# A change to a kernel

A Trainium2 kernel in raw Bass. Each change is traced through the code before it is run; then its result is given, and at the end why.

## The inputs

From the reference program:

~~~python
D_MODEL = 2048
BATCH = 1
SEQ = 256
DEPTH = 1
ALPHA = (2.0 * DEPTH) ** 0.25
BETA = (8.0 * DEPTH) ** -0.25
LN_EPS = 1e-5
RMS_EPS = 1e-5
SSD_D_INNER = 2 * D_MODEL
SSD_HEAD_DIM = 64
SSD_N_HEADS = SSD_D_INNER // SSD_HEAD_DIM
SSD_N_GROUPS = 8
SSD_HEADS_PER_GROUP = SSD_N_HEADS // SSD_N_GROUPS
SSD_D_STATE = 128
SSD_CONV_W = 4
SSD_CONV_DIM = SSD_D_INNER + 2 * SSD_N_GROUPS * SSD_D_STATE
SSD_CHUNK = 128
GLA_N_HEADS = 4
GLA_D_KEY = D_MODEL // 2
GLA_D_VALUE = D_MODEL
GLA_HEAD_K = GLA_D_KEY // GLA_N_HEADS
GLA_HEAD_V = GLA_D_VALUE // GLA_N_HEADS
GLA_GATE_RANK = 16
GLA_GATE_NORMALIZER = 16.0
GLA_CHUNK = 64
D_FF = 4 * D_MODEL
IN_SPLIT_SIZES = (SSD_D_INNER, SSD_CONV_DIM, SSD_N_HEADS, GLA_D_KEY, GLA_D_KEY, GLA_D_VALUE, GLA_D_VALUE, GLA_GATE_RANK, D_MODEL, D_MODEL)
D_IN_PROJ = SSD_D_INNER + SSD_CONV_DIM + SSD_N_HEADS + 2 * GLA_D_KEY + 2 * GLA_D_VALUE + GLA_GATE_RANK + 2 * D_MODEL
_first_inputs = first_inputs
DEPTH_2 = 2
GRID_W = 64
def setup_inputs(seed=0):
    out = dict(first_inputs(seed))
    for name, value in second_inputs(seed + 1).items():
        if name != "x":
            out[name + "_2"] = value
    return out
def setup_inputs(seed=0):
    import zlib
    import numpy as np
    out = dict(_drawn_inputs(seed))
    spreads = {}
    factors = {'norm_pre_2': 4.485,
     'norm_post_2': 6.879,
     'a_q_norm_2': 8.0,
     'a_k_norm_2': 8.0,
     'b_q_norm_2': 8.0,
     'b_kv_norm_2': 8.0,
     'c_rpb_2': 8.0}
    for name, (base, spread) in spreads.items():
        noise = np.random.default_rng([zlib.crc32(name.encode()), seed]).standard_normal(out[name].shape)
        drawn = base * np.exp(spread * noise) if base else spread * noise
        out[name] = __import__('jax').numpy.asarray(drawn.astype(out[name].dtype))
    for name, factor in factors.items():
        out[name] = (out[name] * factor).astype(out[name].dtype)
    return out
~~~

## The kernel

This version passes the check below. Parts that the changes do not touch are left out, as marked.

~~~python
from contextlib import ExitStack
import numpy as np
import concourse.bass as bass
import concourse.mybir as mybir
F32 = mybir.dt.float32
F32R = mybir.dt.float32r
ALU = mybir.AluOpType
ACT = mybir.ActivationFunctionType
AX = mybir.AxisListType.X
P = 128
S = 256
NT = S // P
D = 2048
KT = D // P
QK = 2
BLK = 512
NB = D // BLK
RAW_RING = 4
SPLIT_RING = 8
AHEAD = 4
DRAIN, STORE = 3, 5
LEAD = 6
SSD_FIRST, SSD_PACE = 54, 26
GLA_PACE = 26
SSD_IN = 2 * D
SSD_G, SSD_HG, SSD_P, SSD_N = 8, 8, 64, 128
# ... lines 27 to 33 stand in the diff
COL_Z = 0
COL_XBC = SSD_IN
COL_BC = COL_XBC + SSD_IN
COL_DT = COL_XBC + SSD_IN + 2 * SSD_G * SSD_N
COL_Q = COL_DT + SSD_H
COL_K = COL_Q + GLA_H * GLA_K
COL_V = COL_K + GLA_H * GLA_K
COL_G = COL_V + D
COL_GK = COL_G + D
COL_GATE = COL_GK + GLA_R
N_IN = COL_GATE + 2 * D
LAYERS = 2
HD = 128
A_H, A_KV, B_H, C_H = 8, 2, 4, 4
B_QL, B_KVL, B_ROPE = 512, 256, 64
GRID = 64
ROWS = S // GRID
WIN_R, WIN_C = 8, 16
UNIT_H = 4
UW = UNIT_H * HD
QW = HD + B_ROPE
# ... lines 55 to 61 left out
C2_BG = C2_KR + B_ROPE
# ... lines 63 to 94 left out
        key = key if isinstance(key, tuple) else (key,)
# ... lines 96 to 104 left out
class Block:
    def __init__(self, number, first, weight, x0, kts, n, kind, info, every):
        self.number, self.first, self.weight, self.x0, self.kts, self.n = number, first, weight, x0, kts, n
# ... lines 108 to 111 left out
        self.last = first + self.pieces - 1
        self.order, self.tiles = list(range(self.pieces)), None
        self.before, self.ends, self.flush = [], False, False
# ... lines 115 to 165 left out
def rows(ap):
    return ap.rearrange("(t p) n -> p t n", p=P)
def row_of(w, n):
    return w.rearrange("(a n) -> a n", a=1).partition_broadcast(P)
def tokens(t):
    return slice(t * P, (t + 1) * P)
# ... lines 172 to 177 left out
def schedule(i):
    blocks, sides = [], []
    def block(weight, x0, kts, n, kind, *info, every=2):
        first = blocks[-1].last + 1 if blocks else 0
        blocks.append(Block(len(blocks), first, weight, x0, kts, n, kind, info, every))
        return blocks[-1]
    def beside(b, name, *info, at=None):
        sides.append((b.first + (b.every - 1 if at is None else at), name, info))
# ... lines 186 to 205 left out
    into(COL_BC).before = [("start",)]
# ... lines 207 to 216 left out
    for j in range(2 * NB):
# ... lines 218 to 226 left out
    for h in range(NB):
# ... lines 228 to 232 left out
    for j in range(NB):
# ... lines 234 to 237 left out
    for j in range(NB):
        b = block(weight_at(i["w_out"][0], j * BLK, BLK), KT, KT, BLK, "sum", ("mix",), j, True)
    edge_of(0, [b])
    w_down = i["w_down"][0]
    for f in range(FF // D):
        for j in range(NB):
            b = block(weight_at(i["w_up"][0], f * D + j * BLK, BLK), 0, KT, BLK, "hidden", f, j)
# ... lines 245 to 247 left out
        for j in range(NB):
            b = block(weight_at(w_down[f * D:(f + 1) * D], j * BLK, BLK), KT, KT, BLK, "sum", ("down", f), j, True)
# ... lines 250 to 252 left out
    for l in range(LAYERS):
# ... lines 254 to 256 left out
        b = block(weight_at(w_in2, C2_CKV, B_KVL + B_ROPE), 0, KT, B_KVL + B_ROPE, "latent_in", 1, l, every=1)
        edge_into(1 + l, b)
        begin = b.first
# ... lines 260 to 281 left out
        first = A_H + B_H
        for j in range(NB):
            b = block(weight_at(i["w_out_2"][l][:first * P], j * BLK, BLK), KT, first, BLK, "sum",
                      ("heads", l), j, False, every=1)
        b.ends = True
        for j in range(NB):
            b = block(weight_at(i["w_out_2"][l][first * P:], j * BLK, BLK), KT + first, KT - first, BLK, "sum",
                      ("rest", l), j, True)
# ... lines 290 to 293 left out
    sides.sort(key=lambda one: one[0])
    return blocks, sides
def emit(nc, ctx, values, i, out):
    tallies = []
    def tally(name, step=1):
        tallies.append(Tally(nc, ctx, name, values, step))
        return tallies[-1]
# ... lines 301 to 315 left out
    ident = sb("ident", [P, P])
# ... lines 317 to 335 left out
    }
    proj, proj2 = rows(dram["proj"]), rows(dram["proj2"])
    gated = rows(scratch("gated", [S, D]))
    heads_y = rows(scratch("heads_y", [S, SSD_IN]))
    heads_o = rows(scratch("heads_o", [S, D]))
    skew = scratch("skew", [C_H * DR, GRID, P])
    decays = scratch("decays", [NT * SSD_H, P])
    blocks, sides = schedule(i)
    places = [(b, q) for b in blocks for q in range(b.pieces)]
    landed = [tally(f"raw{n}_landed", 16) for n in range(RAW_RING)]
    split_hi = tally("split_hi")
    split_lo = tally("split_lo")
    summed = tally("summed")
    drain_act = tally("drain_act")
    drain_dve = tally("drain_dve")
    stored = [tally(f"stored{n}", 16) for n in range(2)]
    branch_out = [tally(f"branch{n}_out", 16) for n in range(2)]
    load = [tally(f"load{n}", 16) for n in range(4)]
# ... lines 354 to 359 stand in the diff
    out_done = tally("out_done", 16)
    start = stage("start")
    shared = stage("shared", "pe act dve pool")
    ssd = stage("ssd")
    turned = stage("turned")
    gla = stage("gla")
    merge = stage("merge")
    total_up = stage("total", "act dve")
    edge = stage("edge")
    tail = tally("tail")
    hidden = stage("hidden", "pe act dve")
    unit = stage("unit")
    post = stage("post", "act dve")
    def both_landed(b):
        return [sent_off(c) for n in range(2) for c in [last_store(b, n)] if c is not None]
    def sent_off(c):
        return (branch_out if c.kind == "ssd_branch" else stored)[c.half][c.number]
    def last_store(b, half):
# ... lines 378 to 381 left out
    def drained_by(b):
        if b.kind == "shared_in":
            return drain_act[b.number]
        return drain_dve[b.number] if b.own is None else edge.dve["sum", b.own, b.info[1], NT - 1]
# ... lines 386 to 389 left out
    xin = room(NT, D)
# ... lines 391 to 424 left out
    assert room.at <= 3 * D
    room = Room(3 * D)
# ... lines 427 to 433 left out
    total = room(NT, D)
    ln_g, ln_b = room(D), room(D)
    stats, mean_var = room(NT, 6 * NB), room(NT, 2)
# ... lines 437 to 442 left out
    pre_gs = [room(D)]
    junk = drained[:, :, :, :].rearrange("p a t n -> p (a t n)")
    room = Room(NT * D)
    small = room(6, 8)
    kr = room(NT, B_ROPE)
    work2 = room.at
    room = Room(NT * D)
    xr, post_g, sq2, root = room(NT, D), room(D), room(NT, NB), room(2, 1)
    pre_gs.append(room(D))
# ... lines 452 to 454 left out
    tok_of = lambda c: slice(c * GLA_C, (c + 1) * GLA_C)
    part_of = lambda c: slice((c % 2) * GLA_C, (c % 2 + 1) * GLA_C)
# ... lines 457 to 475 left out
    class LatentUnit:
        def __init__(self):
            room = Room(work2)
            self.q, self.kv, self.kr = room(NT, B_H * QW), room(NT, B_H * 2 * HD), room(NT, B_ROPE)
            self.cos, self.sin = room(NT, B_ROPE), room(NT, B_ROPE)
            self.qt, self.kt, self.pt = room(B_H, S), room(B_H, S), room(UNIT_H, S)
            self.qpe, self.kpe = room(B_H, S), room(1, S)
            self.tmp = room(B_H, B_ROPE)
            self.gate = room(NT, UW)
            self.probs = [four(self.q), four(self.qt)]
    class Neighbour:
        def __init__(self):
            room = Room(work2)
            self.q, self.k, self.v, self.gate = room(NT, UW), room(NT, UW), room(NT, UW), room(NT, UW)
            self.qt, self.kt, self.pt = room(C_H, S), room(C_H, S), room(UNIT_H, S)
            self.bias, self.mask = room(NT, C_H * S), room(NT, S)
            self.probs = [four(self.q), four(self.k)]
    ga, la, lu, nu = Grouped(), Latents(), LatentUnit(), Neighbour()
    def tensor():
        pe = nc.tensor
        def turn(b, source, n=4):
            for k in range(n):
# ... lines 498 to 503 stand in the diff
                if k >= 4:
                    pe.wait_ge(*start.dve["lo", k - 4])
                turn(4 + k % 4, xin[:, t, n * BLK:(n + 1) * BLK]).then_inc(*start.pe("turned", k))
        def at_start():
            pe.wait_ge(*start.dve["zeros"])
            for _ in range(WARM):
                pe.matmul(bank[7][:, 0:P], drained[:, 1, 0, 0:P], drained[:, 1, 0, 0:P], start=True, stop=True)
            turn_input(0)
            yield
        def shared_columns(b, q):
            p = b.first + q
            r = p % SPLIT_RING
            pe.wait_ge(*split_lo[p])
            o = bank[2 * b.half][0:b.n, 0:S]
            for k in range(b.per):
                xk = b.tile(q, k)
                a, z_ = q == 0 and k == 0, q == b.pieces - 1 and k == b.per - 1
                pe.matmul(o, w_lo[:, r, k, 0:b.n], x_hi[:, xk, :], start=a, stop=False)
                pe.matmul(o, w_hi[:, r, k, 0:b.n], x_hi[:, xk, :], start=False, stop=False)
                op = pe.matmul(o, w_hi[:, r, k, 0:b.n], x_lo[:, xk, :], start=False, stop=z_)
            op.then_inc(*summed(p))
        def ssd_shared():
            yield 5
            pe.wait_ge(*drain_act[start_of["shared_in",].number])
            for t in range(NT):
                op = pe.transpose(bank[6][:, t * SSD_H:(t + 1) * SSD_H], drained[0:SSD_H, 1, 0, tokens(t)],
                                  ident[0:SSD_H, 0:SSD_H])
# ... lines 531 to 541 left out
            pe.transpose(bank[6][:, 0:P], flat(tab[:, CS:CS + 2, :]), ident[:, :]).then_inc(*shared.pe("cst"))
        def ssd_group(g):
# ... lines 544 to 551 left out
            for n in (2, 0, 1):
                for c in (2 * n, 2 * n + 1):
                    for t in range(NT):
                        op = pe.transpose(bank[CONV_BANK[n]][:, (c % 2) * S + t * P:(c % 2) * S + (t + 1) * P],
                                          uin[:, t, c * P:(c + 1) * P], ident[:, :])
# ... lines 557 to 562 left out
            pe.transpose(bank[4][:, S:S + P], cv[:, 4, 0:P], ident[:, :]).then_inc(*ssd.pe("bt", g))
            yield SSD_STEP["x"]
            pe.wait_ge(*ssd.act["conv", g, 3])
            for t in range(NT):
                for c in range(4):
                    op = pe.transpose(bank[5 + t][:, c * P:(c + 1) * P], cv[:, c, tokens(t)], ident[:, :])
# ... lines 569 to 597 left out
        def gla_head(h):
# ... lines 599 to 613 left out
            for src, b, name in ((g_q, 5, "q"), (g_k, 6, "k")):
                for kk in range(2):
                    for t in range(NT):
                        op = pe.transpose(bank[b][:, kk * S + t * P:kk * S + (t + 1) * P],
                                          src[:, t, kk * P:(kk + 1) * P], ident[:, :])
# ... lines 619 to 651 left out
        def turn_heads_o():
            for n in range(NB):
# ... lines 654 to 677 left out
        def turn_heads(key, source, banks, width, heads):
            for hh in range(heads):
                for t in range(NT):
                    op = pe.transpose(bank[banks[hh // 2]][0:width, (hh % 2) * S + t * P:(hh % 2) * S + (t + 1) * P],
                                      source(hh, t), ident[:, :])
            op.then_inc(*unit.pe(*key))
        def attend(key, at, parts, value, probs, pt, gate):
# ... lines 685 to 692 left out
            def turn_probs(t):
                pe.wait_ge(*unit.act["exp", *key, t, 3])
                for hh in range(UNIT_H):
                    for kt in range(NT):
                        at = ((hh % 2) * NT + kt) * P
                        op = pe.transpose(bank[4 + hh // 2][:, at:at + P], probs[t][:, hh, kt * P:(kt + 1) * P],
                                          ident[:, :])
# ... lines 700 to 717 left out
            for t in range(NT):
                pe.wait_ge(*unit.dve["gated", *key, t])
                turn(6 + t, gate[:, t, :]).then_inc(*unit.pe("turned_out", *key, t))
        def grouped(l, u):
            key = (l, "a", u)
            yield UNIT_STEP["turn"]
            pe.wait_ge(*unit.dve["q", *key])
            turn_heads(("q", *key), lambda h, t: ga.q[:, t, h * HD:(h + 1) * HD], (4, 5), HD, UNIT_H)
            pe.wait_ge(*unit.dve["k", *key])
            turn_heads(("k", *key), lambda h, t: ga.k[:, t, :], (6,), HD, 1)
            yield from attend(key, UNIT_STEP["scores"], [(lambda h: ga.qt[:, h, :], lambda h: ga.kt[:, 0, :])],
                              lambda h, kt: ga.v[:, kt, :], ga.probs, ga.pt, ga.gate)
        def latent_unit(l):
            key = (l, "b", 0)
            yield UNIT_STEP["turn2"]
            pe.wait_ge(*unit.dve["k", *key])
            turn_heads(("q", *key), lambda h, t: lu.q[:, t, h * QW:h * QW + HD], (4, 5), HD, B_H)
            turn_heads(("kpe", *key), lambda h, t: kr[:, t, :], (6,), B_ROPE, 1)
            yield UNIT_STEP["turn"]
# ... lines 737 to 745 stand in the diff
            yield UNIT_STEP["turn2"]
            pe.wait_ge(*load[0]["unit", *key])
            turn_heads(("q", *key), lambda h, t: nu.q[:, t, h * HD:(h + 1) * HD], (4, 5), HD, C_H)
            turn_heads(("k", *key), lambda h, t: nu.k[:, t, h * HD:(h + 1) * HD], (6, 7), HD, C_H)
            yield from attend(key, UNIT_STEP["scores"], [(lambda h: nu.qt[:, h, :], lambda h: nu.kt[:, h, :])],
                              lambda h, kt: nu.v[:, kt, h * HD:(h + 1) * HD], nu.probs, nu.pt, nu.gate)
        stages = {"start": at_start, "shared": ssd_shared, "ssd": ssd_group, "lower": turned_lower,
                  "gla_begin": nothing, "gla": gla_head, "heads_o": turn_heads_o, "sum_begins": nothing,
                  "edge": nothing, "skew": nothing, "latents": latents, "grouped": grouped,
                  "latent_unit": latent_unit, "neighbour": neighbour, "post_begins": nothing}
        def result(b):
            if b.kind == "gla_branch":
                j = b.info[0]
                for t in range(NT):
                    if j:
                        pe.wait_ge(*merge.dve["lo", j - 1, t])
                    pe.wait_ge(*merge.dve["merged", j, t])
                    turn(6 + t, merged[:, b.half, t, :]).then_inc(*merge.pe("turned", j, t))
            if b.kind == "hidden":
                f, j = b.info
                for t in range(NT):
                    if f or j:
                        pe.wait_ge(*hidden.dve["lo", *((f, j - 1) if j else (f - 1, NB - 1)), t])
                    pe.wait_ge(*drain_dve[b.number])
                    turn(6 + t, hid[:, b.half, t, :]).then_inc(*hidden.pe("turned", f, j, t))
        def factor_ready(b, q, ts):
# ... lines 772 to 777 left out
            if b.kind == "sum" and b.info[1] == 0 and q % 2 == 0:
# ... lines 779 to 783 left out
                if what[0] == "heads":
                    pe.wait_ge(*unit.dve["out_lo", what[1], *(("a", 0), ("a", 1), ("b", 0))[k], 1])
                if what[0] == "rest":
                    pe.wait_ge(*unit.dve["out_lo", what[1], "c", 0, 1])
# ... lines 788 to 797 left out
        def stream():
            beside = Beside(stages, sides)
            for b, q, ts in in_turn(blocks):
                p = b.first + q
# ... lines 802 to 830 left out
                op.then_inc(*summed(p))
                if b.number == 0 and q < NB - 1:
# ... lines 833 to 842 left out
    def scalar():
        act = nc.scalar
        A = act.activation
        def convert(p):
            b, q = places[p]
            act.wait_ge(*landed[p % RAW_RING][p])
            if p >= SPLIT_RING:
                act.wait_ge(*summed[p - SPLIT_RING])
            A(w_hi[:, p % SPLIT_RING, 0:b.per, 0:b.n], raw[:, p % RAW_RING, 0:b.per, 0:b.n], ACT.Copy).then_inc(
                *split_hi(p))
        def high(b, x0, t, n=4):
            full = bank[b][:, 0:n * P].rearrange("p (k n) -> p k n", k=n)
            return A(x_hi[:, x0:x0 + n, tokens(t)], full, ACT.Copy)
        def all_stored(b):
            for s in both_landed(b):
                act.wait_ge(*s)
        def root_of(st, key, ap):
            act.wait_ge(*st.dve[("recip", *key)])
            A(ap, ap, ACT.Sqrt).then_inc(*st.act("root", *key))
        def log1p_exp(st, key, to, e, u):
            act.wait_ge(*st.dve[("abs", *key)])
            A(e, e, ACT.Exp, scale=-1.0).then_inc(*st.act("exp", *key))
# ... lines 865 to 875 stand in the diff
                act.wait_ge(*start.pe["turned", k])
                high(4 + k % 4, 4 * (k // 2), k % 2).then_inc(*start.act("hi", k))
            yield
        def ssd_shared():
            yield 2
            act.dma_start(tri, i["causal"]).then_inc(*load[0]("tri"))
            act.dma_start(dt_bias, row_of(i["ssd_dt_bias"][0], SSD_H)).then_inc(*load[0]("dt_bias"))
            act.dma_start(alog, row_of(i["ssd_A_log"][0], SSD_H)).then_inc(*load[0]("alog"))
            act.dma_start(tab[:, DD, :], row_of(i["ssd_D"][0], SSD_H)).then_inc(*load[0]("shared"))
            yield 9
            log1p_exp(shared, (), flat(tab[:, DT:DT + 2, :]), flat(t_b), flat(t_c))
            act.wait_ge(*load[0]["shared"])
            A(alog, alog, ACT.Exp).then_inc(*shared.act("a"))
            yield 14
            act.wait_ge(*shared.dve["cs"])
            A(flat(tab[:, EC:EC + 2, :]), flat(tab[:, CS:CS + 2, :]), ACT.Exp).then_inc(*shared.act("ec"))
            act.wait_ge(*shared.dve["left"])
            A(alog, alog, ACT.Exp).then_inc(*shared.act("left"))
# ... lines 894 to 898 left out
        def ssd_group(g):
            if g == 0:
                all_stored(start_of["dram", "proj", COL_XBC])
                act.wait_ge(*side_out["decays"])
            else:
                all_stored(start_of["dram", "proj", COL_XBC + g * BLK])
# ... lines 905 to 922 left out
            for n in (2, 0, 1):
# ... lines 924 to 930 left out
                for c in (2 * n, 2 * n + 1):
                    A(cv[:, c, :], ut[:, c, 0:S], ACT.Copy, scale=cw[:, c, 0:1]).then_inc(*ssd.act("first", g, c))
# ... lines 933 to 950 left out
            all_stored(start_of["dram", "proj", COL_Z + g * BLK])
# ... lines 952 to 954 left out
            act.dma_start(nw, row_of(i["ssd_norm_w"][0][g * CH:(g + 1) * CH], CH)).then_inc(*load[1]("ssd", g))
# ... lines 956 to 979 left out
        def turned_lower():
# ... lines 981 to 987 left out
            all_stored(start_of["dram", "proj", COL_GATE])
            gate_of(s_gate, s_grow, 0, 0)
            end = start_of["ssd_branch", 0].first
            for n in range(4):
                for t in range(NT):
# ... lines 993 to 995 left out
                    if t == 0:
                        act.wait_ge(*summed[end - KT // QK + 2 * n + 1])
# ... lines 998 to 1001 left out
        def gla_begin():
# ... lines 1003 to 1013 left out
            act.dma_start(gnw, row_of(i["gla_norm_w"][0], GLA_V)).then_inc(*load[2]("low"))
            yield
        def gla_head(h):
# ... lines 1017 to 1019 left out
            all_stored(start_of["dram", "proj", COL_G])
# ... lines 1021 to 1030 left out
            all_stored(start_of["dram", "proj", COL_G + h * BLK])
# ... lines 1032 to 1036 left out
            for c in (0, 2, 1):
                for kk in range(2):
                    at = slice(kk * S + c * GLA_C, kk * S + (c + 1) * GLA_C)
# ... lines 1040 to 1062 left out
        def turn_heads_o():
# ... lines 1064 to 1066 left out
            for n in range(NB):
                act.dma_start(total[:, :, n * BLK:(n + 1) * BLK], heads_o[:, :, n * BLK:(n + 1) * BLK]).then_inc(
                    *load[n]("heads_o", n))
            begin = start_of["ssd_branch", NB - 1].first
            for n in range(NB):
                for t in range(NT):
# ... lines 1073 to 1075 left out
                    act.wait_ge(*summed[begin + 2 * n + 1])
                    high(4 + k % 4, 4 * n, t).then_inc(*merge.act("o_hi", k))
        def gate_of(gate, grow, j, which):
            at = COL_GATE + which * D + j * BLK
            act.dma_start(gate, proj[:, :, at:at + BLK]).then_inc(*mix_in[which](j))
            act.dma_start(grow, row_of(i["gate_bias"][0, which][j * BLK:(j + 1) * BLK], BLK)).then_inc(
# ... lines 1082 to 1086 left out
        def others(j):
            if j:
                act.wait_ge(*merge.dve["merged", j - 1, NT - 1])
            all_stored(start_of["ssd_branch", j])
            act.dma_start(other, gated[:, :, j * BLK:(j + 1) * BLK]).then_inc(*other_in(j))
            gate_of(m_gate, m_grow, j, 1)
        def sum_begins(n):
            if n == 0:
# ... lines 1095 to 1097 left out
                for t in range(NT):
                    act.dma_start(total[:, t, :], rows(i["x"][0])[:, t, :]).then_inc(*load[1]("total"))
# ... lines 1100 to 1107 left out
            act.dma_start(ln_g, row_of(i[rows_of[0]][0], D)).then_inc(*load[1]("ln", n))
            yield
            yield
            if n == 0:
                act.wait_ge(*drain_dve[start_of["ssd_branch", NB - 1].number])
            act.dma_start(ln_b, row_of(i[rows_of[1]][0], D)).then_inc(*load[1]("ln", n))
# ... lines 1114 to 1119 left out
            if n == 1:
                act.dma_start(pre_gs[0], row_of(i["norm_pre_2"][0], D)).then_inc(*load[2]("pre", 0))
        def edge_stage(n):
            def squares(t):
                l = n - 2
                for j in (NB - 2, NB - 1):
                    act.wait_ge(*edge.dve["sum", n, j, t])
                    act.wait_ge(*post.act.now)
                    A(junk[:, t * BLK:(t + 1) * BLK], total[:, t, j * BLK:(j + 1) * BLK], ACT.Square,
                      accum_out=sq2[:, t, j:j + 1]).then_inc(*post.act("square", l, j, t))
# ... lines 1130 to 1133 left out
            def send(t, chunk):
                act.wait_ge(*edge.dve["y", n, chunk])
                act.dma_start(rows(out[0])[:, t, :], total[:, t, :]).then_inc(*out_done(n - 1, t))
# ... lines 1137 to 1140 left out
            A(spare, ident[:, 0:1], ACT.Sqrt).then_inc(*edge.act("ready", n))
# ... lines 1142 to 1149 left out
            if n == 3:
                for m, (c, t) in enumerate(CHUNKS):
                    act.wait_ge(*edge.dve["y", n, m])
                    cols = slice(c * BLK, (c + 1) * BLK)
                    act.dma_start(rows(out[0])[:, t, cols], total[:, t, cols]).then_inc(*out_done(n - 1, m))
# ... lines 1155 to 1184 left out
        def latents(l):
            act.dma_start(la.gq, row_of(i["b_q_norm_2"][l], B_QL)).then_inc(*load[0]("latents", l))
            act.dma_start(la.gkv, row_of(i["b_kv_norm_2"][l], B_KVL)).then_inc(*load[0]("latents", l))
# ... lines 1188 to 1211 left out
        def attend(key, at, probs, pt, scale, of_bias, gate, gate_col, x0):
# ... lines 1213 to 1239 left out
            for t in range(NT):
                act.wait_ge(*unit.pe["turned_out", *key, t])
                high(6 + t, x0, t).then_inc(*unit.act("out_hi", *key, t))
        def fetch_gate(key, gate, col):
            all_stored(start_of["dram", "proj2", col // BLK * BLK if col < C2_CQ else col, key[0]])
            act.dma_start(gate, proj2[:, :, col:col + UW]).then_inc(*gate_in(*key))
        def grouped(l, u):
            key = (l, "a", u)
            if u:
                act.wait_ge(*unit.pe["turned_out", l, "a", u - 1, NT - 1])
                act.wait_ge(*unit.dve["out_lo", l, "a", u - 1, NT - 1])
# ... lines 1251 to 1255 left out
            all_stored(start_of["dram", "proj2", C2_AK, l])
            all_stored(start_of["dram", "proj2", at, l])
# ... lines 1258 to 1260 left out
            if u == 0:
                act.dma_start(ga.gq, row_of(i["a_q_norm_2"][l], HD)).then_inc(*load[0]("unit", *key))
                act.dma_start(ga.gk, row_of(i["a_k_norm_2"][l], HD)).then_inc(*load[0]("unit", *key))
                act.dma_start(ga.cos, rows(i["cos128"])).then_inc(*load[0]("unit", *key))
                act.dma_start(ga.sin, rows(i["sin128"])).then_inc(*load[0]("unit", *key))
# ... lines 1266 to 1273 left out
        def latent_unit(l):
            key = (l, "b", 0)
            act.wait_ge(*unit.pe["turned_out", l, "a", 1, NT - 1])
            act.wait_ge(*unit.dve["out_lo", l, "a", 1, NT - 1])
            lat = rows(dram["latent"])
            for n in range(4):
                all_stored(start_of["dram", "latent", n * BLK, l])
            act.dma_start(lu.q, lat[:, :, 0:B_H * QW]).then_inc(*load[0]("unit", *key))
            act.dma_start(lu.kv, lat[:, :, 2 * BLK:4 * BLK]).then_inc(*load[0]("unit", *key))
            act.dma_start(lu.cos, rows(i["cos64"])).then_inc(*load[0]("unit", *key))
            act.dma_start(lu.sin, rows(i["sin64"])).then_inc(*load[0]("unit", *key))
            yield UNIT_STEP["turn2"]
            out_of_banks(("q", *key), lu.qt, (4, 5), HD)
            out_of_banks(("kpe", *key), lu.kpe, (6,), B_ROPE)
            yield UNIT_STEP["turn"]
            out_of_banks(("qpe", *key), lu.qpe, (4, 5), B_ROPE)
            out_of_banks(("k", *key), lu.kt, (6, 7), HD)
            yield from attend(key, UNIT_STEP["scores"], lu.probs, lu.pt, QW ** -0.5, False, lu.gate, C2_BG, KT + A_H)
        def neighbour(l):
            key = (l, "c", 0)
            act.wait_ge(*unit.pe["turned_out", l, "b", 0, NT - 1])
            act.wait_ge(*unit.dve["out_lo", l, "b", 0, NT - 1])
            for to, at in ((nu.q, C2_Q), (nu.k, C2_K), (nu.v, C2_V)):
                all_stored(start_of["dram", "proj2", at, l])
                act.dma_start(to, proj2[:, :, at:at + UW]).then_inc(*load[0]("unit", *key))
            yield UNIT_STEP["turn2"]
            out_of_banks(("q", *key), nu.qt, (4, 5), HD)
            out_of_banks(("k", *key), nu.kt, (6, 7), HD)
# ... lines 1302 to 1315 stand in the diff
                  "edge": edge_stage, "skew": make_skew, "latents": latents, "grouped": grouped,
                  "latent_unit": latent_unit, "neighbour": neighbour, "post_begins": post_begins}
        def scaled(b):
            if b.kind == "latent_in" or b.info[0] == "proj2":
                act.wait_ge(*edge.act["root", 1 + b.info[-1], "hs"])
                return {"scale": hs[:, 0, :]}
            return {}
        def result(b):
            before = store_before(b)
            if b.kind == "shared_in":
                act.wait_ge(*summed[b.last])
                A(drained[0:b.n, b.half, 0, 0:S], bank[2 * b.half][0:b.n, 0:S], ACT.Copy).then_inc(
                    *drain_act(b.number))
            if b.kind == "dram":
                act.wait_ge(*summed[b.last])
                if before:
                    act.wait_ge(*sent_off(before))
                    if before.kind == "shared_in":
# ... lines 1334 to 1336 left out
            if b.kind == "latent_in":
                n, l = b.info
                act.wait_ge(*summed[b.last])
# ... lines 1340 to 1346 left out
            if b.kind == "gla_branch":
                j = b.info[0]
                sigmoid(m_gate, 1, j)
                for t in range(NT):
                    act.wait_ge(*merge.pe["turned", j, t])
                    if j == 0 and t == 0:
                        act.wait_ge(*summed[start_of["gla_branch", 0].first - 1])
                    high(6 + t, KT + 4 * j, t).then_inc(*merge.act("hi", j, t))
                if j + 1 < NB:
                    others(j + 1)
            if b.kind == "hidden":
                f, j = b.info
                if j == 0:
                    act.wait_ge(*summed[start_of["hidden", f, 0].first - 1])
# ... lines 1361 to 1363 left out
            if b.kind == "sum":
                what, j, _ = b.info
                if what[0] == "rest":
                    act.wait_ge(*drain_dve[b.number])
                    for t in range(NT):
                        if j or t:
                            act.wait_ge(*post.act.now)
                        A(junk[:, t * BLK:(t + 1) * BLK], total[:, t, j * BLK:(j + 1) * BLK], ACT.Square,
                          accum_out=sq2[:, t, j:j + 1]).then_inc(*post.act("square", what[1], j, t))
        def store(b):
            if b.kind == "ssd_branch":
# ... lines 1375 to 1378 left out
                if h + 1 < NB:
                    gate_of(s_gate, s_grow, h + 1, 0)
        def stream():
            beside = Beside(stages, sides)
            for b in blocks:
# ... lines 1384 to 1386 left out
                for q in range(b.pieces):
                    p = b.first + q
# ... lines 1389 to 1401 left out
        act.wait_ge(*out_done.now)
        for t in branch_out + [side_out]:
            act.wait_ge(*t.now)
    def vector():
# ... lines 1406 to 1463 left out
        def ssd_group(g):
# ... lines 1465 to 1474 left out
            def conv(tiles):
                for c in tiles:
                    dve.wait_ge(*ssd.act["first", g, c])
# ... lines 1478 to 1564 left out
        def gla_head(h):
# ... lines 1566 to 1579 left out
            STT(flat(e2), flat(e3), -1.0, flat(e2), ALU.add, ALU.subtract).then_inc(*gla.dve("rest", h))
# ... lines 1581 to 1634 left out
        def turn_heads_o():
            for n in range(NB):
# ... lines 1637 to 1645 left out
        def edge_stage(n):
            ends = [b for b in blocks if b.own == n]
            def sums(t):
                for b in ends:
                    what, j, _ = b.info
                    dve.wait_ge(*(summed[b.last] if t else tail[b.number]))
                    dve.wait_ge(*drain_dve.now)
                    some = total[:, t, j * BLK:(j + 1) * BLK]
                    TT(some, bank[2 * b.half + t][:, :], some, ALU.add).then_inc(*edge.dve("sum", n, j, t))
                dve.wait_ge(*edge.dve.now)
                if n < 2:
                    dve.bn_stats(stats[:, t, 6 * (NB - 1):], some).then_inc(*edge.dve("stats", n, t))
                    dve.wait_ge(*edge.dve.now)
                    dve.bn_aggr(mean_var[:, t, :], stats[:, t, :]).then_inc(*edge.dve("mean", n, t))
                    dve.wait_ge(*edge.dve.now)
                    r = mean_var[:, t, 1:2]
                    root_of(edge, (n, t), r, r, 1, 1e-5)
                else:
                    for j in (NB - 2, NB - 1):
                        times_gain(n - 2, j, (t,))
                    dve.tensor_reduce(root[:, t, :], sq2[:, t, :], AX, ALU.add).then_inc(*edge.dve("squares", n, t))
                    dve.wait_ge(*edge.dve.now)
                    root_of(edge, (n, t), root[:, t, :], root[:, t, :], D, 1e-6)
                    dve.wait_ge(*post.dve.now)
                dve.wait_ge(*edge.act["root", n, t])
            def chunk(m):
                c, t = CHUNKS[m]
                cols = slice(c * BLK, (c + 1) * BLK)
                some = total[:, t, cols]
                if n < 2:
                    STT(some, some, mean_var[:, t, 0:1], ln_g[:, cols], ALU.subtract, ALU.mult).then_inc(
                        *edge.dve("centred", n, m))
# ... lines 1678 to 1684 stand in the diff
                    dve.wait_ge(*load[2]["pre", n - 1])
                    if m >= HN_RING:
                        dve.wait_ge(*edge.pe["turned", n, m - HN_RING])
                    dve.wait_ge(*edge.dve.now)
                    TT(hns[n - 1][:, m % HN_RING, :], some, pre_gs[n - 1][:, cols], ALU.mult).then_inc(
                        *edge.dve("chunk", n, m))
            def low(m):
                c, t = CHUNKS[m]
                dve.wait_ge(*edge.act["hi", n, m])
                lower(4 + m % 4, 4 * c, t).then_inc(*edge.dve("lo", n, m))
            if n >= 2:
                times_gain(n - 2, NB - 3)
            sums(0)
            chunk(0)
            chunk(1)
            if n == 3:
                chunk(4)
                chunk(6)
# ... lines 1703 to 1724 left out
            if n:
# ... lines 1726 to 1729 left out
                root_of(edge, (n, "hs"), both, both, D, 1e-6)
# ... lines 1731 to 1780 left out
        def attend(key, at, probs, scale, bias, gate, x0):
# ... lines 1782 to 1823 left out
            for t in range(NT):
                dve.wait_ge(*unit.act["out_hi", *key, t])
                lower(6 + t, x0, t).then_inc(*unit.dve("out_lo", *key, t))
# ... lines 1827 to 1834 left out
            root_of(unit, (*key, "q"), rq, rq, 1, HD * 1e-6)
            yield UNIT_STEP["norm"] + 1
            if u == 0:
                with_gain(l, "q", ga.gq)
                with_gain(l, "k", ga.gk)
            dve.wait_ge(*unit.act["root", *key, "k"])
            TT(ga.k, ga.k, wide(rk.unsqueeze(2), [P, NT, HD]), ALU.mult).then_inc(*unit.dve("scaled", *key, "k"))
            dve.wait_ge(*unit.dve.now)
            for t in range(NT):
                yield UNIT_STEP["norm"] + 1 + 2 * t
                one = lambda a: a[:, t, :].rearrange("p (h n) -> p h n", n=HD)
                (cq, sq), (ck, sk) = ga.tables["q"], ga.tables["k"]
                rope(one(ga.q), UNIT_H, HD, cq[:, t, :], sq[:, t, :], one(ga.tmp), ("q", *key) if t else ("q0", *key))
                rope(ga.k[:, t:t + 1, :], 1, HD, ck[:, t, :], sk[:, t, :], ga.tmp2[:, t:t + 1, 0:HD],
                     ("k", *key) if t else ("k0", *key))
            dve.wait_ge(*unit.act["root", *key, "q"])
            yield from attend(key, UNIT_STEP["scores"], ga.probs, None, None, ga.gate, KT + 4 * u)
        def latent_unit(l):
# ... lines 1853 to 1858 stand in the diff
                heads = lu.q[:, t, :].rearrange("p (h n) -> p h n", n=QW)[:, :, HD:QW]
                rope(heads, B_H, B_ROPE, lu.cos[:, t, :], lu.sin[:, t, :], lu.tmp, ("q" if t else "q0", *key))
                dve.wait_ge(*unit.dve.now)
                rope(kr[:, t:t + 1, :], 1, B_ROPE, lu.cos[:, t, :], lu.sin[:, t, :], lu.tmp[:, 0:1, :],
                     ("k" if t else "k0", *key))
            yield from attend(key, UNIT_STEP["scores"], lu.probs, QW ** -0.5, None, lu.gate, KT + A_H)
        def neighbour(l):
            key = (l, "c", 0)
            yield UNIT_STEP["scores"] - 1
            dve.wait_ge(*bias_in[key[0]])
            for t in range(NT):
                bt = nu.bias[:, t, :].rearrange("p (h n) -> p h n", h=C_H)
                TT(bt, bt, wide(nu.mask[:, t, :].unsqueeze(1), [P, C_H, S]), ALU.add).then_inc(
                    *unit.dve("mask", *key, t))
            dve.wait_ge(*unit.dve.now)
# ... lines 1874 to 1880 stand in the diff
                TT(some, some, post_g[:, j * BLK:(j + 1) * BLK], ALU.mult).then_inc(*post.dve("gain", l, j, t))
        def nothing(*_):
            yield
        stages = {"start": at_start, "shared": ssd_shared, "ssd": ssd_group, "lower": turned_lower,
                  "gla_begin": gla_begin, "gla": gla_head, "heads_o": turn_heads_o, "sum_begins": nothing,
                  "edge": edge_stage, "skew": make_skew, "latents": latents, "grouped": grouped,
                  "latent_unit": latent_unit, "neighbour": neighbour, "post_begins": nothing}
        def out_of_bank(b, to, sums):
            if b.kind == "latent_in" or b.info[0] == "proj2":
                dve.wait_ge(*edge.act["root", 1 + b.info[-1], "hs"])
                return TS(to, sums, hs[:, 1, :], None, ALU.mult)
            return dve.tensor_copy(to, sums)
        def result(b):
            before = store_before(b)
            dve.wait_ge(*summed[b.last])
            if b.kind == "shared_in":
                return
            if b.kind == "dram":
# ... lines 1899 to 1949 left out
            if b.kind == "sum":
# ... lines 1951 to 1955 left out
                if what[0] == "heads" and j == 0:
                    dve.wait_ge(*out_done[what[1], NT - 1])
                if what[0] == "rest" and j == 0:
# ... lines 1959 to 1966 left out
                if what in (("mix",), ("down", FF // D - 1)):
# ... lines 1968 to 1971 left out
                if what[0] == "rest" and j:
                    times_gain(what[1], j - 1)
        def stream():
            beside = Beside(stages, sides)
            for b in blocks:
# ... lines 1977 to 1979 left out
                for q in range(b.pieces):
                    p = b.first + q
# ... lines 1982 to 1991 left out
    def gpsimd():
        pool = nc.gpsimd
        pool.wait_ge(*start.pe["turned", 7])
        pool.memset(ones, 1.0).then_inc(*shared.pool("ones"))
        def sends(some):
            for b in some:
                pool.wait_ge(*drain_act[b.number])
                if b.kind == "shared_in":
                    pool.dma_start(dram["shared"], drained[0:b.n, b.half, 0, 0:S]).then_inc(*stored[b.half](b.number))
                    continue
                pool.wait_ge(*drain_dve[b.number])
                to = rows(dram[b.info[0]])[:, :, b.info[1]:b.info[1] + b.n]
                pool.dma_start(to, drained[:, b.half, :, 0:b.n]).then_inc(*stored[b.half](b.number))
        def biases(l):
            pool.wait_ge(*unit.pe["turned_out", l, "b", 0, NT - 1])
            pool.wait_ge(*unit.dve["out_lo", l, "b", 0, NT - 1])
            pool.wait_ge(*side_out["skew", l])
            pool.dma_start(nu.mask, rows(i["window"])).then_inc(*bias_in(l))
            for r in range(ROWS):
                half = slice((r % 2) * GRID, (r % 2 + 1) * GRID)
                for hh in range(C_H):
# ... lines 2013 to 2031 stand in the diff
            for part in b.weight(b.order[q]):
                width = part.shape[-1]
                sp.dma_start(raw[:, slot, 0:b.per, col:col + width], part).then_inc(*landed[slot](p))
                col += width
    sync()
    tensor()
    scalar()
    vector()
    gpsimd()
    return {t.name: t.values for t in tallies}
def constants():
    j, t = np.arange(P)[:, None], np.arange(P)[None, :]
    same = (j // GLA_C) == (t // GLA_C)
    most = np.where((j % GLA_C) <= np.arange(GLA_C)[None, :], np.finfo(np.float32).max, 0.0)
    c = {"most64": most, "least64": -most, "identity": j == t, "causal": j <= t, "causal64": ((j <= t) & same) / 16.0}
    tok = np.arange(S)
    for n, name in ((HD, "128"), (B_ROPE, "64")):
        half = n // 2
# ... lines 2050 to 2058 left out
    first = np.clip(col - WIN_C // 2, 0, GRID - WIN_C)[:, None]
    c["window"] = np.where((col[None, :] >= first) & (col[None, :] < first + WIN_C), 0.0, MASKED)
# ... lines 2061 to 2075 left out
def kernel(**inputs):
# ... lines 2077 to 2082 left out
    one = build(shapes, (1, S, D))
# ... lines 2084 to 2088 left out
~~~

## The check

Each version is built for the chip and then run in the instruction-level simulator with its race detector on. The run must end, and the outputs must be finite and agree with the reference within bounds. A version can fail by a data race, a semaphore race, a deadlock, NaN or inf, wrong values, a read of memory that it has not written, or a refusal by the build. The simulator fills memory that was never written with NaN and refuses most reads of bytes that still belong to an earlier tile. The race detector takes semaphore waits and drains, with what follows from them, as order. Queue order serves between TensorE's matmuls and transposes, except in the row-tile case below; on another engine it does not order a compute instruction's write after an earlier compute instruction's read, whatever the distance. It also counts as data races, when nothing orders them, two engines on one PSUM bank and 32-partition quadrant, reads included; two matmuls from different row tiles of one tiling mode into one bank and quadrant; and two Pool instructions in which different Q7 cores both read or both write the same 16 partitions, the cores being counted from each operand's start partition. A wait on an engine's compute instruction covers its earlier compute instructions. Most reads of SBUF or PSUM bytes last written under another tensor's name are refused, padding included.

## Change 1, to the kernel above

~~~diff
--- before.py
+++ after.py
@@ -27,7 +27,7 @@
 SSD_H = SSD_G * SSD_HG
 CONV_W = 4
 CONV_T = 6
-WARM = 10
+WARM = 8
 GLA_H, GLA_K, GLA_V, GLA_C, GLA_R = 4, 256, 512, 64, 16
 FF = 4 * D
 ALPHA = 2.0 ** 0.25
@@ -354,6 +354,9 @@
     half_in = [tally(f"half{n}_in", 16) for n in range(2)]
     gate_in = tally("gate_in", 16)
     bias_in = tally("bias_in", 16)
+    post_in = [tally(f"post{j}_in", 16) for j in range(NB)]
+    xr_in = [tally(f"xr{j}_in", 16) for j in range(NB)]
+    ident_in = tally("ident_in", 16)
     mix_in = [tally(f"mix{n}_in", 16) for n in range(2)]
     other_in = tally("other_in", 16)
     side_out = tally("side_out", 16)
@@ -498,6 +501,8 @@
                 op = pe.transpose(bank[b][:, k * P:(k + 1) * P], source[:, k * P:(k + 1) * P], ident[:, :])
             return op
         def turn_input(n):
+            if n == 0:
+                pe.wait_ge(*ident_in[()])
             pe.wait_ge(*load[n]["x", n])
             for t in range(NT):
                 k = 2 * n + t
@@ -737,9 +742,10 @@
             pe.wait_ge(*unit.act["kpe", *key])
             turn_heads(("qpe", *key), lambda h, t: lu.q[:, t, h * QW + HD:(h + 1) * QW], (4, 5), B_ROPE, B_H)
             turn_heads(("k", *key), lambda h, t: lu.kv[:, t, h * 2 * HD:h * 2 * HD + HD], (6, 7), HD, B_H)
+            pe.wait_ge(*unit.dve["rest_k", *key])
             yield from attend(key, UNIT_STEP["scores"],
                               [(lambda h: lu.qt[:, h, :], lambda h: lu.kt[:, h, :]),
-                               (lambda h: lu.qpe[0:B_ROPE, h, :], lambda h: lu.kpe[0:B_ROPE, 0, :])],
+                               (lambda h: lu.qpe[:, h, :], lambda h: lu.kpe[:, 0, :])],
                               lambda h, kt: lu.kv[:, kt, h * 2 * HD + HD:(h + 1) * 2 * HD], lu.probs, lu.pt, lu.gate)
         def neighbour(l):
             key = (l, "c", 0)
@@ -865,11 +871,7 @@
             act.wait_ge(*st.dve[("u", *key)])
             A(to, u, ACT.Ln).then_inc(*st.act("ln", *key))
         def at_start():
-            act.dma_start(ident[:, :], i["identity"]).then_inc(*load[0]("identity"))
-            x = rows(i["x"][0])
-            for n in range(NB):
-                act.dma_start(xin[:, :, n * BLK:(n + 1) * BLK], x[:, :, n * BLK:(n + 1) * BLK]).then_inc(
-                    *load[n]("x", n))
+            act.dma_start(ident[:, :], i["identity"]).then_inc(*ident_in())
             for k in range(8):
                 if k % 2 == 0:
                     convert(k // 2)
@@ -1302,14 +1304,11 @@
             yield from attend(key, UNIT_STEP["scores"], nu.probs, nu.pt, HD ** -0.5, True, nu.gate, C2_G,
                               KT + A_H + B_H)
         def post_begins(l):
+            all_stored(start_of["sum", ("rest", l), 0, True])
             act.wait_ge(*unit.pe["turned_out", l, "c", 0, NT - 1])
             act.wait_ge(*unit.dve["out_lo", l, "c", 0, NT - 1])
-            act.wait_ge(*out_done[l, NT - 1])
-            act.dma_start(post_g, row_of(i["norm_post_2"][l], D)).then_inc(*load[1]("post", l))
             if l + 1 < LAYERS:
                 act.dma_start(pre_gs[l + 1], row_of(i["norm_pre_2"][l + 1], D)).then_inc(*load[2]("pre", l + 1))
-            act.dma_start(xr, rows(out[0])).then_inc(*load[0]("xr", l))
-            all_stored(start_of["sum", ("rest", l), 0, True])
             yield
         stages = {"start": at_start, "shared": ssd_shared, "ssd": ssd_group, "lower": turned_lower,
                   "gla_begin": gla_begin, "gla": gla_head, "heads_o": turn_heads_o, "sum_begins": sum_begins,
@@ -1678,7 +1677,7 @@
                     dve.wait_ge(*edge.dve.now)
                     op = STT(some, some, mean_var[:, t, 1:2], ln_b[:, cols], ALU.mult, ALU.add)
                 else:
-                    dve.wait_ge(*load[0]["xr", n - 2])
+                    dve.wait_ge(*xr_in[c][n - 2])
                     op = STT(some, some, root[:, t, :], xr[:, t, cols], ALU.mult, ALU.add)
                 op.then_inc(*edge.dve("chunk" if n == 0 else "y", n, m))
                 if n in (1, 2):
@@ -1853,6 +1852,8 @@
             key = (l, "b", 0)
             yield UNIT_STEP["norm"]
             dve.wait_ge(*load[0]["unit", *key])
+            dve.memset(lu.qpe[B_ROPE:P, :, :], 0.0).then_inc(*unit.dve("rest_q", *key))
+            dve.memset(lu.kpe[B_ROPE:P, :, :], 0.0).then_inc(*unit.dve("rest_k", *key))
             for t in range(NT):
                 if t:
                     dve.wait_ge(*unit.dve.now)
@@ -1874,7 +1875,7 @@
             yield from attend(key, UNIT_STEP["scores"], nu.probs, HD ** -0.5,
                               nu.bias.rearrange("p t (h n) -> p t h n", h=C_H), nu.gate, KT + A_H + B_H)
         def times_gain(l, j, ts=tuple(range(NT))):
-            dve.wait_ge(*load[1]["post", l])
+            dve.wait_ge(*post_in[j][l])
             for t in ts:
                 dve.wait_ge(*post.act["square", l, j, t])
                 some = total[:, t, j * BLK:(j + 1) * BLK]
@@ -2013,19 +2014,37 @@
                     pool.dma_start(nu.bias[half, r // 2, hh * S:(hh + 1) * S].rearrange("p (a b) -> p a b", a=ROWS),
                                    bass.AP(skew.tensor, (hh * DR + ROWS - 1 - r) * GRID * P + GRID - 1,
                                            [[P - 1, GRID], [GRID * P, ROWS], [1, GRID]])).then_inc(*bias_in(l))
+        def residual(l):
+            pool.wait_ge(*unit.pe["turned_out", l, "c", 0, NT - 1])
+            pool.wait_ge(*unit.dve["out_lo", l, "c", 0, NT - 1])
+            pool.wait_ge(*out_done[l, NT - 1])
+            p = start_of["sum", ("rest", l), 0, True].first - 2
+            for j in range(NB):
+                if j % 2 == 0:
+                    pool.wait_ge(*summed[p])
+                    p += 1
+                cols = slice(j * BLK, (j + 1) * BLK)
+                pool.dma_start(post_g[:, cols], row_of(i["norm_post_2"][l][cols], BLK)).then_inc(*post_in[j](l))
+            for j in range(NB):
+                pool.wait_ge(*summed[p])
+                p += 1
+                cols = slice(j * BLK, (j + 1) * BLK)
+                pool.dma_start(xr[:, :, cols], rows(out[0])[:, :, cols]).then_inc(*xr_in[j](l))
         sent = [b for b in blocks if b.kind == "dram"]
         sends([b for b in blocks if b.kind == "shared_in" or b.kind == "dram" and b.info[0] == "proj"])
         for l in range(LAYERS):
             sends([b for b in sent if b.info[0] in ("proj2", "latent") and b.info[-1] == l])
             biases(l)
+            residual(l)
         for t in stored:
             pool.wait_ge(*t.now)
     def sync():
         sp = nc.sync
         for p, (b, q) in enumerate(places):
             slot = p % RAW_RING
-            if p == 2:
-                sp.wait_ge(*load[1]["x", 1])
+            if p < NB:
+                sp.dma_start(xin[:, :, p * BLK:(p + 1) * BLK], rows(i["x"][0])[:, :, p * BLK:(p + 1) * BLK]).then_inc(
+                    *load[p]("x", p))
             if p >= RAW_RING:
                 sp.wait_ge(*split_lo[p - RAW_RING])
             col = 0
~~~

### Trace

1. Hunks in order.
- `WARM` 10 to 8: warm-up matmuls into bank 7.
- New tallies `post_in[4]`, `xr_in[4]`, `ident_in`, step 16.
- PE `turn_input(0)` waits on `ident_in[()]`.
- PE `latent_unit` waits on `rest_k`, and its second score part takes 128 partitions of `lu.qpe`, `lu.kpe` instead of 64.
- ACT `at_start` loads only `ident`; the four x loads leave it.
- ACT `post_begins` moves `all_stored` first and drops the `out_done` wait and the post_g and xr loads.
- DVE waits move to `xr_in[c]` and `post_in[j]`; two memsets fill partitions 64 to 127.
- Pool gains `residual(l)`.
- SP issues the x loads and drops its wait at p == 2.

2. Warm-up. Eight matmuls write `bank[7][:, 0:P]`, each with `start=True, stop=True`, behind `start.dve["zeros"]`. Later bank 7 transposes are TensorE instructions behind them. The count carries no data.

3. Does x arrive under the right count? `sync()` is emitted first, so `load[p]("x", p)` for p = 0..3 is each semaphore's first increment, value 16. The waits `load[n]["x", n]` ask 16. ACT's next use, `load[0]("tri")`, comes in `ssd_shared`, after ACT waited on `start.pe["turned", k]` for k = 0..7. Turned 7 follows PE's waits on all four x loads, so no later increment can meet an x wait. The same holds for `load[1]` to `load[3]`.

4. The removed SP wait. For p = 0..3 raw slots 0..3 are fresh; at p = 4, `split_lo[0]` guards slot 0. SP issues x0, piece 0, x1, piece 1 and so on, with no wait among them, and no other wait hangs on the deleted line. It was pacing.

5. Is `ident` ready at every reader? PE waits on it before its first transpose. `ident_in()` records the empty key, which `ident_in[()]` looks up, since `()` is a tuple. ACT's `ident[:, 0:1]` read in `edge_stage` comes after its waits on PE's turned transposes, which follow the ident wait. PE is in order for the rest.

6. Zero rows. `dve.memset(lu.qpe[B_ROPE:P, :, :], 0.0)` covers partitions 64..127, 4 × 256 fp32; `lu.kpe` likewise 1 × 256. ACT's `out_of_banks` for qpe and kpe is called with `B_ROPE`, so it fills partitions 0..63. The halves are disjoint, and all 128 rows are written before the matmul: PE waits on `rest_k`, and that covers `rest_q` issued just before. The contribution of rows 64..127 is zero times zero, so the sum is unchanged. Contraction over 128 partitions starting at 0 is legal on both operands.

7. Could the memset overwrite live bytes of `ga`? Queue order on DVE does not order its write after its own earlier reads. The memset follows `load[0]["unit", (l, "b", 0)]`. Those loads are issued by ACT after `unit.pe["turned_out", l, "a", 1, NT - 1]` and `unit.dve["out_lo", l, "a", 1, NT - 1]`. The out_lo wait covers DVE's earlier reads, turned_out covers PE's, and out_lo itself follows ACT's out_hi. So all three engines are closed off from the earlier unit.

8. Does a later `lu` write spoil the zeros? In room units: q 1536, kv 2048, kr, cos and sin 128 each, qt, kt and pt 1024 each, so qpe occupies 7040..8064 and kpe 8064..8320. `probs` views q and qt, outside that span; tmp starts at 8320. DVE's following rope uses lu.q and tmp, so there is no overlap with the new writes. Layer 1 runs the memsets again.

9. Removed ACT waits in `post_begins`. turned_out and out_lo stay ahead of `pre_gs[l + 1]`. `all_stored` still precedes the squares into `junk`, which aliases `drained`. Moving it earlier asks for stores that Pool issues in `sends` before `biases(l)` and `residual(l)`, so it waits on nothing later. The `out_done` wait guarded only the read of out, now on Pool with the same wait.

10. Does `residual` overwrite live bytes? xr and post_g lie over the unit buffers. Pool waits on turned_out and out_lo of unit c, the same pair ACT used. Its own mask and bias DMAs into `nu` were awaited by DVE through `bias_in` before that unit's softmax. For l = 1, DVE's layer-0 reads of xr and post_g precede `out_lo` of layer 1.

11. Deadlock by numbers. Let F be the first piece of rest block 0; it has KT - 12 = 4 k-tiles, two pieces. Pool waits on F-2 (post 0, 1), F-1 (post 2, 3), then F..F+3 (xr 0..3), which are the last heads pieces and rest blocks 0 and 1. Rest 0 and 1 need banks from heads 2 and 3, which DVE drains before any `times_gain`. The first gain is `times_gain(l, 0)` in rest block 1's result, waiting on `post_in[0]`, which hangs only on F-2. xr is wanted only in `edge_stage`, after sums of the last blocks. No wait turns back. Layer 1 stores follow once F+3 is reached.

12. DRAM hazard on `out`. Pool waits on `out_done[l, NT - 1]`, the full count of the earlier sends. Edge 2 sends row tile t after its y chunk; reaching all columns took `xr_in[0..3][0]`, each a completed read over both row tiles. At n == 3, chunk m writes only column c, after `xr_in[c][1]`; the other columns' reads touch different bytes.

13. Semaphore race on the new tallies? Each `post_in[j]` and `xr_in[j]` gets one DMA per layer, 16 then 32. The second increment comes after Pool's wait on layer 1's `out_lo`, later in DVE order than its layer-0 waits. ACT's next `out_done` increment follows a y that needed `xr_in`, hence Pool's `out_done` wait. On `load[0]`, the next increment after unit c is layer 1's latents, behind ACT's wait on turned_out c, after PE's wait on those loads. Nine more semaphores are taken; the full total cannot be formed.

14. Gains and columns. `times_gain` reads `post_g[:, j * BLK:(j + 1) * BLK]`, exactly what `post_in[j]` marks; chunk column c matches xr column c. Broadcast source rows of 512 are ordinary DMA reads, legal from Pool. The bodies of `attend`, `make_skew` and DVE's result waits are left out; nothing printed contradicts the change.

15. Weighing: no fault was found. The riskiest new access is the memset over old `ga` bytes, closed by `load[0]["unit", *key]` behind ACT's out_lo wait; next is Pool's xr read of out, closed by `out_done[l, NT - 1]`. The forecast is that the version should pass, with the left-out lines as the remaining doubt.

Verdict before the run: it passes the check (chance of passing: 86 in 100).

### Result

The version passed the check. It also gave the right result on a Trainium2 chip.

## Why change 1 passed

A near version failed with a semaphore race:

~~~text
SemaphoreRace: PE (I-2028) waits for semaphore $121 input_in >= 16, which can be met by SP (I-49) (incremented it to 16) and also by SP (I-55) (incremented it to 64): on hardware the wait may pass after either.
~~~

From that version to this one (the hunks that bear on the fault; 5 others are left out):

~~~diff
--- before.py
+++ after.py
@@ -355,5 +355,7 @@
     gate_in = tally("gate_in", 16)
     bias_in = tally("bias_in", 16)
-    input_in = tally("input_in", 16)
+    post_in = [tally(f"post{j}_in", 16) for j in range(NB)]
+    xr_in = [tally(f"xr{j}_in", 16) for j in range(NB)]
+    ident_in = tally("ident_in", 16)
     mix_in = [tally(f"mix{n}_in", 16) for n in range(2)]
     other_in = tally("other_in", 16)
@@ -501,6 +503,6 @@
         def turn_input(n):
             if n == 0:
-                pe.wait_ge(*load[0]["identity"])
-            pe.wait_ge(*input_in[n])
+                pe.wait_ge(*ident_in[()])
+            pe.wait_ge(*load[n]["x", n])
             for t in range(NT):
                 k = 2 * n + t
@@ -870,5 +872,5 @@
             A(to, u, ACT.Ln).then_inc(*st.act("ln", *key))
         def at_start():
-            act.dma_start(ident[:, :], i["identity"]).then_inc(*load[0]("identity"))
+            act.dma_start(ident[:, :], i["identity"]).then_inc(*ident_in())
             for k in range(8):
                 if k % 2 == 0:
@@ -2029,5 +2045,5 @@
             if p < NB:
                 sp.dma_start(xin[:, :, p * BLK:(p + 1) * BLK], rows(i["x"][0])[:, :, p * BLK:(p + 1) * BLK]).then_inc(
-                    *input_in(p))
+                    *load[p]("x", p))
             if p >= RAW_RING:
                 sp.wait_ge(*split_lo[p - RAW_RING])
~~~

The easiest place to break is the start. SP now issues four x loads with no wait among them while PE consumes them one at a time. `*load[p]("x", p)` keeps this right: each load has its own semaphore, and `pe.wait_ge(*load[n]["x", n])` asks for 16, which only that load can supply. The next use, such as ACT's `load[0]("tri")`, comes after ACT has waited for `start.pe["turned", k]` up to 7, hence after PE's x waits.

The near version put all four on one tally: `*input_in(p)` and `pe.wait_ge(*input_in[n])`. Its message says PE I-2028's wait for `input_in >= 16`, likely the first x wait, can be met by SP I-49 (to 16) and by SP I-55 (to 64). The message gives the checker's rule. The Trainium skill's DMA page gives the chip's reason: a DMA's sixteen increments land independently, so two in-flight DMAs sharing a semaphore can fill a count before the first has landed.

The identity moved to `ident_in` too. Left on `load[0]`, ACT's identity load and SP's x0 would share a semaphore with no order between them; that combination was not run.

The trace in hindsight. The forecast was right. Step 3 decided it: one first increment per semaphore, value 16, with the next use behind turned 7.

Step 11 is false in saying `post_in[0]` "hangs only on F-2". `residual` first waits on `turned_out`, `out_lo` and `out_done[l, NT - 1]`, and only then on `summed` of F-2. None of the three turns back on the gain, so the conclusion stands.

Step 8 recounts correctly: 1536 + 2048 + 384 + 3072 = 7040, then 8064 and 8320. Step 5 checked that the identity arrives.

Steps 12 and 14 lean on left-out lines (`CHUNKS`, the calls of `send`, `attend`). The pass settles those doubts for the simulator, including the semaphore total. The chip result is reported separately.

To carry over. When loads move to a queue that issues them back to back, check that each load awaited separately has its own semaphore among them, and that any other DMA's increment of it is ordered before the load, after that wait or after the load's own increment, unless the wait asks for the total.
